# A change to a kernel

A Trainium2 kernel in raw Bass. Each change is traced through the code before it is run; then its result is given, and at the end why.

## The inputs

From the reference program:

~~~python
D_MODEL = 2048
BATCH = 1
SEQ = 256
DEPTH = 1
CTX_LEN = 256
GRID_W = 64
HEAD_DIM = 128
DA_HEADS = 8
DA_HALF = HEAD_DIM // 2
MLA_HEADS = 8
MLA_NOPE = 128
MLA_ROPE = 64
MLA_V = 128
Q_RANK = 384
KV_RANK = 256
ROPE_DIM = 64
ROPE_BASE = 10000.0
D_FF = 5632
CONV_W = 3
N_MOD = 6
EPS = 1e-6
Q_BLOCK = 128
DA_WIDTH = DA_HEADS * HEAD_DIM
MLA_WIDTH = MLA_HEADS * MLA_V
MIX_WIDTH = DA_WIDTH + MLA_WIDTH
MLA_QK = MLA_NOPE + MLA_ROPE
IN_WIDTH = 3 * DA_WIDTH + Q_RANK + KV_RANK + MLA_ROPE
DA_SCALE = 1.0 / math.sqrt(DA_HALF)
MLA_SCALE = 1.0 / math.sqrt(MLA_QK)
DEPTH_2 = 2
DN_QK_HEADS = 8
DN_V_HEADS = 16
DN_DK = 128
DN_DV = 128
DN_CONV = 4
DN_CHUNK = 64
SW_HEADS = 8
SW_PATTERNS = ((128, 1), (512, 4), (2048, 16))
SW_GROUPS = 3
SW_BLOCK = 128
ROPE_THETA = 500000.0
ROPE_DIM_2 = HEAD_DIM // 4
SC_WIDTH = 3072
SC_CONV = 3
A_Q = DN_QK_HEADS * DN_DK
A_K = DN_QK_HEADS * DN_DK
A_V = DN_V_HEADS * DN_DV
A_Z = A_V
B_Q = SW_GROUPS * SW_HEADS * HEAD_DIM
B_Z = B_V
def setup_inputs(seed=0):
    out = dict(first_inputs(seed))
    for name, value in second_inputs(seed + 1).items():
        if name != "x":
            out[name + "_2"] = value
    return out
def setup_inputs(seed=0):
    import zlib
    import numpy as np
    out = dict(_drawn_inputs(seed))
    spreads = {}
    factors = {'norm1_w': 4.827,
     'q_norm_w': 8.0,
     'kv_norm_w': 8.0,
     'lambda_q1': 4.41,
     'lambda_q2': 64.0,
     'lambda_k2': 3.883,
     'subln_w': 3.724,
     'conv_b': 8.0,
     'norm2_w': 4.902}
    for name, (base, spread) in spreads.items():
        noise = np.random.default_rng([zlib.crc32(name.encode()), seed]).standard_normal(out[name].shape)
        drawn = base * np.exp(spread * noise) if base else spread * noise
        out[name] = __import__('jax').numpy.asarray(drawn.astype(out[name].dtype))
    for name, factor in factors.items():
        out[name] = (out[name] * factor).astype(out[name].dtype)
    return out
~~~

## The kernel

This version passes the check below. Parts that the changes do not touch are left out, as marked.

~~~python
import math
from contextlib import ExitStack
import numpy as np
import concourse.bass as bass
from concourse import mybir
F32 = mybir.dt.float32
F32R = mybir.dt.float32r
ALU = mybir.AluOpType
ACT = mybir.ActivationFunctionType
AX = mybir.AxisListType.X
P = 128
SEQ = 256
TILES = SEQ // P
D = 2048
KT = D // P
# ... lines 16 to 18 left out
RING = 4
EPS = 1e-6
HEADS = 8
# ... lines 22 to 51 left out
MIX_KT = 24
# ... lines 53 to 56 left out
ADA_COLS = D // CHUNK
# ... lines 58 to 67 left out
class Count:
    def __init__(self, engine, sem):
        self.engine, self.sem, self.n, self.loop_at = engine, sem, 0, None
    def begin(self, i, first, per_turn):
        self.loop_at = (i, first, per_turn, self.n)
    def end(self, last):
        i, first, per_turn, start = self.loop_at
# ... lines 75 to 88 left out
        self.p0, self.c0 = pieces, accs
# ... lines 90 to 94 left out
def build_program(nc, A, out):
    with ExitStack() as ctx:
        sems = {}
        def sem(name):
            if name not in sems:
                sems[name] = ctx.enter_context(nc.semaphore(name))
            return sems[name]
# ... lines 102 to 111 left out
        def region(start, end):
            pos = [start]
            def put(name, shape, dt=F32):
                t = place(name, shape, dt, at=pos[0])
                pos[0] += (int(np.prod(shape[1:])) * 4 + 31) // 32 * 32
                assert pos[0] <= end, (name, pos[0] - end)
                return t
            return put
        raw = [place(f"raw{s}", [P, GROUP, CHUNK]) for s in range(RING)]
        w_hi = [place(f"w_hi{s}", [P, GROUP, CHUNK], F32R) for s in range(RING)]
        w_lo = [place(f"w_lo{s}", [P, GROUP, CHUNK], F32R) for s in range(RING)]
        A0 = top[0]
        a_hi = place("a_hi", [P, KT, SEQ], F32R)
        a_lo = place("a_lo", [P, KT, SEQ], F32R)
        B0 = top[0]
        b_hi = place("b_hi", [P, MIX_KT, SEQ], F32R)
        b_lo = place("b_lo", [P, MIX_KT, SEQ], F32R)
# ... lines 129 to 141 left out
        condf = place("condf", [P, KT, 2])
# ... lines 143 to 146 left out
        C = {}
# ... lines 148 to 151 left out
        m1 = col[:, pos:pos + 2 * KT].rearrange("p (k j) -> p k j", j=2)
        sh1 = col[:, pos + 2 * KT:pos + 4 * KT].rearrange("p (k j) -> p k j", j=2)
        pos += 4 * KT
# ... lines 155 to 168 left out
        layer("wo", A["w_o"][0], 4, KT, 4)
        layer("up0", A["w_up"][0], 12, KT, 4)
        layer("down0", A["w_down"][0], 4, 24, 8, k0=0)
        layer("up1", A["w_up"][0], 10, KT, 4)
        layer("down1", A["w_down"][0], 4, 20, 8, k0=24)
        hyb = A["hyb_w_in_2"][0]
        for name, chunks in HYBRID:
            layer(name, hyb, chunks, KT, 4)
        layer("hout", A["hyb_w_out_2"][0], 4, 24, 8)
        layer("scin", A["sc_w_in_2"][0], 4 * SC_W // CHUNK, KT, 4)
# ... lines 179 to 181 left out
        MOD = dram("mod_rows", (2, ADA_COLS, CHUNK))
# ... lines 183 to 194 left out
        def load_piece(sp, L, p, kt, n_k, c_at, ncols=CHUNK, i=None, step=0):
            s = p % RING
            if p >= N_PROJ + RING or i is not None:
                sp.wait_ge(sem("lo_done"), at(p - RING + 1, i, step))
# ... lines 199 to 202 left out
        def load_chunk(sp, L, n, c_at, ncols=CHUNK, i=None, step=0, skip=0):
# ... lines 204 to 206 left out
        def split_hi(act, L, n, g, ncols=CHUNK, i=None, step=0):
            p, n_k = L.p0 + n * L.per + g, L.groups[g][1]
            s = p % RING
            act.wait_ge(sem(f"landed{s}"), at(16 * (p // RING + 1 - LAND0[s]), i, step * 16 // RING))
            act.wait_ge(sem("piece_used"), at(p - RING + 1, i, step))
            nc.scalar.activation(w_hi[s][:, 0:n_k, 0:ncols], raw[s][:, 0:n_k, 0:ncols], ACT.Copy
                                 ).then_inc(sem("hi_done"), 1)
        def split_lo(dve, L, n, g, ncols=CHUNK, i=None, step=0):
            p, n_k = L.p0 + n * L.per + g, L.groups[g][1]
            s = p % RING
# ... lines 217 to 220 left out
        def split_chunk(split, eng, L, n, ncols=CHUNK, i=None, step=0, hooks={}, skip=0):
            for g in range(L.per):
                if g in hooks:
                    hooks[g]()
                if g >= skip:
                    split(eng, L, n, g, ncols, i, step)
            if "end" in hooks:
                hooks["end"]()
# ... lines 229 to 233 left out
        def matmul_chunk(pe, L, n, c, acts, ncols=CHUNK, i=None, step=0, cstep=0, hooks={}, by_tile=False):
            for j in range(len(acts)):
                wait_acc_free(pe, c + j, i, cstep)
            tail = L.per - RING if by_tile else L.per
            for g, (kt0, n_k) in enumerate(L.groups[:tail]):
                if g in hooks:
                    hooks[g]()
                p = L.p0 + n * L.per + g
                s = p % RING
                pe.wait_ge(sem("lo_done"), at(p + 1, i, step))
                for k in range(n_k):
                    kt = kt0 + k
                    for j, (hi, lo) in enumerate(acts):
                        for t in range(TILES):
                            o = ps[:, acc_pair(c + j) + t, 0:ncols]
                            h, l = hi(kt, t), lo(kt, t)
                            nc.tensor.matmul(o, h, w_hi[s][:, k, 0:ncols], start=kt == 0, stop=False)
                            nc.tensor.matmul(o, h, w_lo[s][:, k, 0:ncols], start=False, stop=False)
                            last = nc.tensor.matmul(o, l, w_hi[s][:, k, 0:ncols], start=False,
                                                    stop=kt == L.groups[-1][0] + L.groups[-1][1] - 1)
                last.then_inc(sem("piece_used"), 1)
            if by_tile:
                hi, lo = acts[0]
                for t in range(TILES):
                    for g, (kt0, n_k) in enumerate(L.groups[tail:]):
                        p = L.p0 + n * L.per + tail + g
                        s = p % RING
                        pe.wait_ge(sem("lo_done"), p + 1)
                        for kt in range(kt0, kt0 + n_k):
                            o = ps[:, acc_pair(c) + t, 0:ncols]
                            h, l, k = hi(kt, t), lo(kt, t), kt - kt0
                            nc.tensor.matmul(o, h, w_hi[s][:, k, 0:ncols], start=kt == 0, stop=False)
                            nc.tensor.matmul(o, h, w_lo[s][:, k, 0:ncols], start=False, stop=False)
                            last = nc.tensor.matmul(o, l, w_hi[s][:, k, 0:ncols], start=False,
                                                    stop=kt == L.groups[-1][0] + L.groups[-1][1] - 1)
                        if t == 1:
                            last.then_inc(sem("piece_used"), 1)
                    if t == 0:
                        last.then_inc(sem("tile_done"), 1)
# ... lines 273 to 280 stand in the diff
            eng.wait_ge(sem("piece_used"), at(L.p0 + (n + 1) * L.per, i, step))
        def tile_of(buf, first=0):
            return lambda kt, t: buf[:, first + kt, t * P:(t + 1) * P]
        RAW_PROJ = 2
        LAND0 = [N_PROJ // RING - N_PROJ // RAW_PROJ] * RAW_PROJ + [N_PROJ // RING] * (RING - RAW_PROJ)
        N_FIRST = N_ADA * RING
        ADA_RING = 5
        LATE_ORDER = tuple(part * ADA_COLS + c for part in (3, 4, 2) for c in range(ADA_COLS))
        N_LATE = len(LATE_ORDER)
        UNITS = KT // 2
# ... lines 291 to 295 left out
        W0 = base + RING * GROUP * CHUNK * 4
        PIECE_BYTES = GROUP * CHUNK * 4
        BH, BL = B0 + KT * SEQ * 4, B0 + (MIX_KT + KT) * SEQ * 4
# ... lines 299 to 304 left out
        condr = put_l("condr", [P, KT, 2])
# ... lines 306 to 308 left out
        z_x = place("z_x", [P, KT, SEQ], at=A0 + KT * SEQ * 4)
        z_c = place("z_c", [P, KT, SEQ], at=B0 + MIX_KT * SEQ * 4)
        def ada_load(sp, n):
            if n >= ADA_RING:
                sp.wait_ge(sem("ada_used"), n - ADA_RING + 1)
            sp.dma_start(ada_ring[n % ADA_RING][:], A["pack_ada"][ADA_ORDER[n // RING], n % RING]
# ... lines 315 to 333 left out
        def ada_first(pe, n):
            M, g = n // RING, n % RING
# ... lines 336 to 341 left out
            for k in range(GROUP):
                last = nc.tensor.matmul(ps[32 * k:32 * k + 2, 4 + M % 2, :], condf[:, g * GROUP + k, :],
                                        ada_ring[n % ADA_RING][:, k, :], start=g == 0, stop=g == RING - 1)
# ... lines 345 to 354 left out
        def ada_copy(dve, M):
            dve.wait_ge(sem("ada_used"), RING * (M + 1))
# ... lines 357 to 359 left out
        def ada_out(dve, chain, M):
            part, c = divmod(ADA_ORDER[M], ADA_COLS)
# ... lines 362 to 396 left out
        def h_split(j):
            of_ctx, kt = z_place(j)
            return (b_hi if of_ctx else a_hi)[:, kt:kt + 2, :], (b_lo if of_ctx else a_lo)[:, kt:kt + 2, :]
        def h_form(dve, j):
            of_ctx, kt = z_place(j)
            dve.wait_ge(sem("z_done"), j + 1)
            if j >= 2:
                dve.wait_ge(sem("flip_lo"), j - 1)
# ... lines 405 to 408 left out
        def h_low(dve, j):
            hi, lo = h_split(j)
            dve.wait_ge(sem("flip_hi"), j + 1)
            nc.vector.tensor_tensor(lo, tmp_f(j), hi.bitcast(F32), ALU.subtract).then_inc(sem("flip_lo"), 1)
# ... lines 413 to 415 left out
        def ada_pe(pe):
# ... lines 417 to 419 left out
            for n in range(N_FIRST):
# ... lines 421 to 424 left out
                if n % RING == 0 and n:
                    ada_total(pe, n // RING - 1)
# ... lines 427 to 432 left out
        def ada_act(act):
# ... lines 434 to 449 left out
            for j in range(11, KT):
# ... lines 451 to 463 left out
        def x_again(sp):
            sp.wait_ge(sem("flip_t"), KT)
            for t in range(TILES):
                sp.dma_start(X[:, t, :], A["x"][0, t * P:(t + 1) * P, :]).then_inc(sem("x_in"), 16)
        def ada_dve(dve, chain):
# ... lines 469 to 507 left out
            forms(12, KT)
        NORMS = ("n1", "n1c", "n2", "n3", "fn", "n4", "ln")
        SQUARES = {"n2": 8, "n3": 16, "n4": 8, "ln": 8}
        X_PARTS = {"n2": 2, "n3": 7, "n4": 2, "ln": 3}
        DIAGS = ("n1", "n1c", "n2", "n3", "n4")
        FLIPS = {"h": KT, "lat": 7, "mix": KT // 2, "n2": KT // 2, "n3": KT // 2,
                 "mix2": MIX_KT // 2, "n4": KT // 2}
        FLIP_BANKS = {"mix": 4, "n3": 2, "mix2": 2, "n4": 2}
        def flips_before(name):
            return sum(list(FLIPS.values())[:list(FLIPS).index(name)])
        def copies_before(name):
            return sum(FLIPS[k] for k in list(FLIPS)[:list(FLIPS).index(name)] if k not in FLIP_BANKS)
        def wait_rms(eng, name):
            eng.wait_ge(sem("norm_rms"), NORMS.index(name) + 1)
        def wait_diag(eng, name):
            eng.wait_ge(sem("norm_diag"), DIAGS.index(name) + 1)
        def wait_flipped(eng, name):
            eng.wait_ge(sem("flip_lo"), flips_before(name) + FLIPS[name])
        def squares_until(name, k):
            return TILES * 2 + sum(list(SQUARES.values())[:list(SQUARES).index(name)]) + k
        def x_part_until(name, k):
            return sum(list(X_PARTS.values())[:list(X_PARTS).index(name)]) + k
# ... lines 530 to 536 left out
        def x_squares(act, name, L, n, tiles=range(TILES)):
            c = L.c0 + n
            for t in tiles:
                if n == 3 and t == 0:
                    act.wait_ge(sem("x_part"), x_part_until(name, 1))
                else:
                    act.wait_ge(sem(f"acc_free{c % 2}"), c // 2 + 1)
                square_part(act, name, x_cols(n, t), n, t, 2 * n + t)
        def sum_parts(dve, name, s_at, squares, group=0):
            dve.wait_ge(sem("norm_ss"), squares_until(name, squares))
            nc.vector.reduce_sum(stat[:, s_at:s_at + TILES], part[:, 8 * group:8 * group + 8].rearrange("p (t n) -> p t n", t=TILES),
                                 AX).then_inc(sem("x_part"), 1)
# ... lines 549 to 554 left out
        def norm_stats_act(act, name, srcs, n_ch, s_at):
            for t, src in enumerate(srcs):
                nc.scalar.activation(sq_scratch(n_ch), src, ACT.Square, accum_out=stat[:, s_at + t:s_at + t + 1]
                                     ).then_inc(sem("norm_ss"), 1)
                act.wait_ge(sem("norm_ss"), TILES * NORMS.index(name) + t + 1)
# ... lines 560 to 564 left out
        def norm_diag_dve(dve, name, n, s_at, chain, diag=diag):
            wait_rms(dve, name)
            chain.done(nc.vector.reciprocal(stat[:, s_at:s_at + n], stat[:, s_at:s_at + n]))
            for t in range(n):
                last = nc.vector.tensor_scalar(diag[:, t, :], ident[:], stat[:, s_at + t:s_at + t + 1], None, ALU.mult)
            last.then_inc(sem("norm_diag"), 1)
        def flip_bank(name, j):
            return 6 if name == "mix2" and j < 2 else 4 + j % FLIP_BANKS.get(name, 2)
        def flip_pair(pe, name, src, right, j):
            n_banks = FLIP_BANKS[name] if name in FLIP_BANKS else 2
# ... lines 575 to 580 stand in the diff
                pe.wait_ge(sem("flip_f"), copies_before(name) + j - 1)
            for k in range(2):
                for t in range(TILES):
                    last = flip(ps[:, flip_bank(name, j), (k * TILES + t) * P:(k * TILES + t + 1) * P], src(2 * j + k, t), right(t))
            last.then_inc(sem("flip_t"), 1)
        def norm_factor_dve(dve, name, s_at, chain):
# ... lines 587 to 597 left out
        EARLY_HI = {2: {7: (0, 1)}, 3: {3: (2, 3), "end": (4, 5)}}
        EARLY_LO = {2: {7: (0, 1)}, 3: {4: (2, 3), "end": (4, 5)}}
# ... lines 600 to 605 left out
        def early_lo(dve, name, first, n):
            return {g: (lambda pairs=pairs: flip_lo(dve, name, pairs, c_of("norm_w_2", first), a_hi, a_lo))
                    for g, pairs in EARLY_LO.get(n, {}).items()}
        def x_hooks(pe, name, before, L):
            def ready(g):
# ... lines 611 to 613 left out
                pe.wait_ge(sem("flip_lo"), flips_before(name) + (kt + n_k + 1) // 2)
# ... lines 615 to 619 left out
        def flip_hooks(pe, L, name, src, right, first_wait, ready=None, first=0):
# ... lines 621 to 631 left out
            def before(g):
# ... lines 633 to 635 left out
                pe.wait_ge(sem("flip_lo"), flips_before(name) + pairs_for(g))
            return {g: (lambda g=g: before(g)) for g in range(L.per)}
        def flip_dve(dve, name, n_pairs, scale, shift, hi, lo, hooks={}):
            m = flips_before(name)
            def low(j):
                dve.wait_ge(sem("flip_hi"), m + j + 1)
                nc.vector.tensor_tensor(lo[:, 2 * j:2 * j + 2, :], tmp_f(j), hi[:, 2 * j:2 * j + 2, :].bitcast(F32),
                                        ALU.subtract).then_inc(sem("flip_lo"), 1)
            for j in range(n_pairs):
# ... lines 645 to 647 left out
                if j >= 2:
                    dve.wait_ge(sem("flip_lo"), m + j - 1)
# ... lines 650 to 663 left out
        def flip_hi(act, name, pairs, scale, hi):
            for j in pairs:
                act.wait_ge(sem("flip_t"), flips_before(name) + j + 1)
                for k in [slice(0, 2)] if name in ("mix", "mix2") else [slice(0, 1), slice(1, 2)]:
# ... lines 668 to 670 left out
        def flip_lo(dve, name, pairs, scale, hi, lo):
            for j in pairs:
                dve.wait_ge(sem("flip_hi"), flips_before(name) + j + 1)
                for k in [slice(0, 2)] if name in ("mix", "mix2") else [slice(0, 1), slice(1, 2)]:
                    kt = slice(2 * j + k.start, 2 * j + k.stop)
                    last = nc.vector.scalar_tensor_tensor(lo[:, kt, :], flipped_pair(name, j)[:, k, :], scale(kt.start),
                                                          hi[:, kt, :].bitcast(F32), ALU.mult, ALU.subtract)
                last.then_inc(sem("flip_lo"), 1)
# ... lines 679 to 684 left out
        mix_scale = lambda kt: C["subln_w"] if kt < HEADS else 1.0
        mix2_scale = lambda kt: C["dn_norm_w_2"] if kt < DN_V else 1.0
        def c_of(name, first=0):
# ... lines 688 to 703 left out
        GROUPS = {"in": k_groups(KT, 4), "lat_q": k_groups(KT, 4), "lat_kv": k_groups(KT, 4), "uk": [(0, KV_RANK // P)],
# ... lines 705 to 743 left out
        def proj_sp(sp):
# ... lines 745 to 747 left out
            for p in range(3, N_PROJ):
                if p + RAW_PROJ < N_PROJ:
                    proj_load(sp, p + RAW_PROJ)
                if p in ATT_FIRST:
                    att_first_sp(sp, ATT_FIRST.index(p))
# ... lines 753 to 761 left out
        def proj_hi(act, p):
            _, n_k, ncols = piece(p)
            s = p % RING
            if p == 2:
                act.wait_ge(sem("flip_t"), KT)
# ... lines 767 to 769 left out
            if p >= RING:
                act.wait_ge(sem("piece_used"), p - RING + 1)
            nc.scalar.activation(w_hi[s][:, 0:n_k, 0:ncols], raw[p % RAW_PROJ][:, 0:n_k, 0:ncols], ACT.Copy
                                 ).then_inc(sem("hi_done"), 1)
        def proj_lo(dve, p):
            _, n_k, ncols = piece(p)
            s = p % RING
            if p == 2:
                dve.wait_ge(sem("flip_t"), KT)
# ... lines 779 to 854 left out
        def lat_low(dve, m):
            dve.wait_ge(sem("flip_hi"), LAT0 + m + 1)
            nc.vector.tensor_tensor(lat_lo[m][:], lat_f[m % 2][:], lat_hi[m][:].bitcast(F32), ALU.subtract
                                    ).then_inc(sem("flip_lo"), 1)
        def lat_evict(dve, ms):
            for k, m in enumerate(ms):
                _, name, r = lat_source(m, 0)
                dve.wait_ge(sem("flip_t"), LAT0 + ms[-1] + 1)
                if m >= 2:
                    dve.wait_ge(sem("flip_lo"), LAT0 + m - 1)
# ... lines 865 to 899 left out
        def late_total(pe, M):
            pe.wait_ge(sem("late_used"), UNITS * (M + 1))
            part, c = divmod(LATE_ORDER[M], ADA_COLS)
            if part == 2:
                last = nc.tensor.matmul(ps[0:CT, 7, :], sel4[:, c, :], run[M % 2][:], start=c == 0, stop=c == ADA_COLS - 1)
# ... lines 905 to 910 left out
        def late_out(dve, chain, M):
            part, c = divmod(LATE_ORDER[M], ADA_COLS)
            kt = slice(c * CT, (c + 1) * CT)
            if part == 2 and c < ADA_COLS - 1:
# ... lines 915 to 922 left out
            if part == 4 and c == ADA_COLS - 1:
                dve.wait_ge(sem("cols_out"), N_ADA + M + 1)
                chain.done(nc.vector.scalar_tensor_tensor(C["m2"], C["s2"], 1.0, C["norm2_w"], ALU.add, ALU.mult))
        def gate_out(dve, which, bank):
            dve.wait_ge(sem("gate_b_in"), 16 * (which + 1))
            nc.vector.tensor_tensor(gate_rows[which][0:CT, :], ps[0:CT, bank, :], gate_bias[which][0:CT, :],
                                    ALU.add).then_inc(sem("gate_row"), 1)
        def late_store(act, which):
            act.wait_ge(sem("gate_row"), which + 1)
            act.dma_start(MOD[which], gate_rows[which][0:CT, :]).then_inc(sem("mod_stored"), 16)
        def proj_dve(dve, chain):
            dve.wait_ge(sem("flip_lo"), KT)
# ... lines 935 to 951 left out
        def tile_list(tiles, first, k0=0):
            return lambda kt, t: tiles[first + kt][:, t * P:(t + 1) * P]
        def proj_acts(kind):
# ... lines 955 to 958 left out
            return [(tile_of(a_hi), tile_of(a_lo)), (tile_of(b_hi), tile_of(b_lo))]
        def proj_piece(pe, p, steps=None):
# ... lines 961 to 965 left out
            if steps is None or 0 in steps:
# ... lines 967 to 974 left out
                if j in (K0, QL):
                    pe.wait_ge(sem("flip_lo"), 4 * (g + 1))
                if kind in SHORT:
                    pe.wait_ge(sem("flip_lo"), LAT0 + 7)
                pe.wait_ge(sem("lo_done"), p + 1)
            s = p % RING
# ... lines 981 to 1022 left out
        WO = layers["wo"]
# ... lines 1024 to 1029 left out
        def att_load_qk(eng, h, i=None):
            par = h % 2
            if h < HEADS:
                w = head_col(h, i, HD)
                w = w if i is None else eng.snap(w)
                srcs = (PROJ[SEQ:2 * SEQ, bass.ds(w, HD)], PROJ[:, OFF_K:][:, bass.ds(w, HD)])
                dsts = (q_in[par][:, :, 0:HD], k_in[par][:])
            else:
                wq, wk = head_col(h - HEADS, i, NOPE + ROPE), head_col(h - HEADS, i, NOPE + VD)
                if i is not None:
                    wq, wk = eng.snap(wq), eng.snap(wk)
                srcs = (PQ[:, bass.ds(wq, NOPE + ROPE)], PKV[:, bass.ds(wk, NOPE)])
                dsts = (q_in[par][:], k_in[par][:])
            for d, s_ in zip(dsts, srcs):
                eng.dma_start(d, tok(s_)).then_inc(sem(f"at_qk_in{par}"), 16)
        def att_load_v(sp, h, i=None):
            if h < HEADS:
                w = head_col(h, i, HD)
                src = PROJ[:, OFF_V:][:, bass.ds(w if i is None else sp.snap(w), HD)]
            else:
                w = head_col(h - HEADS, i, NOPE + VD)
                src = PKV[:, NOPE:][:, bass.ds(w if i is None else sp.snap(w), VD)]
            if h >= 2:
# ... lines 1053 to 1059 stand in the diff
                return raw[kt % RING][:].rearrange("p k n -> p (k n)")
            return g2_row[kt % 2][:]
        def g2_load(sp, kt):
            if kt == 0:
                sp.wait_ge(sem("mod_stored"), 16)
            if kt == G2_ATT:
                sp.wait_ge(sem("at_kT"), 2 * HEADS)
                sp.wait_ge(sem("at_roped"), 2 * HEADS)
            if kt >= G2_ATT + 2:
                sp.wait_ge(sem("late_used"), N_UNITS + kt - 1)
            elif RING <= kt < G2_ATT:
                sp.wait_ge(sem("late_used"), N_UNITS + kt - RING + 1)
            sp.dma_start(g2_slot(kt), A["w_ada"][0][kt * P:(kt + 1) * P, 5 * D:6 * D]).then_inc(sem(f"late_in{kt % RING}"), 16)
        def g2_add(dve, kt, c):
            cols = slice(c * CHUNK, (c + 1) * CHUNK)
            w, cs, acc = g2_slot(kt)[:, cols], condf[:, kt, 0:1], g2_run[:, cols]
            if c == 0:
                dve.wait_ge(sem(f"late_in{kt % RING}"), 16 * (N_UNITS // RING + kt // RING + 1))
                if kt:
                    dve.wait_ge(sem("late_used"), N_UNITS + kt)
            if kt == 0:
                last = nc.vector.tensor_scalar(acc, w, cs, None, ALU.mult)
            else:
                last = nc.vector.scalar_tensor_tensor(acc, w, cs, acc, ALU.mult, ALU.add)
            if c == ADA_COLS - 1:
                last.then_inc(sem("late_used"), 1)
        def g2_total(pe):
            pe.wait_ge(sem("late_used"), N_UNITS + KT)
            for c in range(ADA_COLS):
                last = nc.tensor.matmul(ps[0:CT, 5, :], sel4[:, c, :], g2_run[:, c * CHUNK:(c + 1) * CHUNK], start=c == 0,
                                        stop=c == ADA_COLS - 1)
# ... lines 1091 to 1106 left out
        def all_stored(eng):
            eng.wait_ge(sem("stored_x"), 16 * X_STORED[-1])
            eng.wait_ge(sem("stored_c"), 16 * C_STORED[-1])
        def att_sp(sp):
# ... lines 1111 to 1113 left out
            for kt in range(4):
                g2_load(sp, kt)
            gate_bias_load(sp, 1)
            x_again(sp)
            loaded = RING
            for h in range(2, 2 * HEADS):
# ... lines 1120 to 1122 left out
                while loaded < G2_ATT and loaded < g2_rows(2 * h - 2) + RING:
                    g2_load(sp, loaded)
                    loaded += 1
            for kt in range(loaded, G2_ATT):
                g2_load(sp, kt)
            for g, (kt, n_k) in enumerate(WO.groups):
                sp.wait_ge(sem("late_used"), N_UNITS + G2_ATT - RING + g + 1)
                load_piece(sp, WO, WO.p0 + g, kt, n_k, 0)
            for kt in range(G2_ATT, G2_ATT + 2):
                g2_load(sp, kt)
        def rotate(chain, name, parts, i=None):
# ... lines 1134 to 1151 left out
        def att_rope(pool, chain, h, i=None):
# ... lines 1153 to 1240 left out
        def over_heads(eng, emit, chain=None, per=0):
            for first in (0, HEADS):
                emit(first)
                with eng.Fori(0, 3) as i:
# ... lines 1245 to 1248 left out
                    if chain:
                        chain.end(3)
                emit(first + 7)
        def att_pe(pe):
# ... lines 1253 to 1255 left out
            pe.wait_ge(sem("gate_row"), 1)
# ... lines 1257 to 1326 left out
        def att_max(dve, chain, u, i=None):
# ... lines 1328 to 1335 left out
        def att_weights(dve, chain, u, i=None):
# ... lines 1337 to 1348 left out
                dve.wait_ge(sem("at_wflip"), ev2(u - 1, i))
            nc.vector.scalar_tensor_tensor(wt[par][:], ex[par][:, 1, :], mx[par][:, 7:8], ex[par][:, 0, :], ALU.mult, ALU.add
                                           ).then_inc(sem("at_w"), 1)
        def att_out(dve, u, i=None):
            h, t = u // 2, u % 2
# ... lines 1354 to 1360 stand in the diff
        def g2_adds(dve, u):
            first = sum(G2_ADDS[:u])
            for n in range(first, first + G2_ADDS[u]):
                g2_add(dve, n // ADA_COLS, n % ADA_COLS)
        def lambda_dve(dve, chain):
# ... lines 1366 to 1421 left out
        def residual(dve, chain, L, n, m, scaled=False):
            c = L.c0 + n
            chunk_done(dve, L, n)
            dve.wait_ge(sem(f"gate_in{m % 2}"), 16 * (m // 2 + 1))
            g = gate[m % 2][:].unsqueeze(1).to_broadcast([P, TILES, CHUNK])
            nc.vector.tensor_tensor(gated[:], ps[:, acc_pair(c):acc_pair(c) + 2, :], g, ALU.mult
                                    ).then_inc(sem("res_mul"), 1)
            dve.wait_ge(sem("res_mul"), m + 1)
            if m == 0:
                dve.wait_ge(sem("x_in"), 16 * 2 * TILES)
            cols = slice(n * CHUNK, (n + 1) * CHUNK)
            nc.vector.tensor_tensor(X[:, :, cols], X[:, :, cols], gated[:], ALU.add
                                    ).then_inc(sem(f"acc_free{c % 2}"), 1)
            if scaled:
                dve.wait_ge(sem(f"acc_free{c % 2}"), c // 2 + 1)
                scale_part(dve, n, slice(0, TILES))
        def residual_tile(dve, chain, L, m, t, scaled=False):
            n = 3
            c = L.c0 + n
            tile_done(dve, L, n, t)
            if t == 0:
                dve.wait_ge(sem(f"gate_in{m % 2}"), 16 * (m // 2 + 1))
                chain.done(nc.vector.tensor_tensor(gated[:, t], ps[:, acc_pair(c) + t, :], gate[m % 2][:], ALU.mult))
            else:
                nc.vector.tensor_tensor(gated[:, t], ps[:, acc_pair(c) + t, :], gate[m % 2][:], ALU.mult
                                        ).then_inc(sem("res_mul"), 1)
                dve.wait_ge(sem("res_mul"), m + 1)
            last = nc.vector.tensor_tensor(x_cols(n, t), x_cols(n, t), gated[:, t], ALU.add)
            if t == 1:
                last.then_inc(sem(f"acc_free{c % 2}"), 1)
                if scaled:
                    dve.wait_ge(sem(f"acc_free{c % 2}"), c // 2 + 1)
            elif scaled:
                chain.done(last)
            else:
                last.then_inc(sem("x_part"), 1)
            if scaled:
                scale_part(dve, n, slice(t, t + 1))
        fw_g = [place(f"fw_g{i}", [P, D // 2], at=b + 4 * SEQ * 4) for i, b in enumerate((BH, BL))]
        xg = stg[1]
        def scale_sp(sp):
            chunk_done(sp, DOWN[0], 3)
# ... lines 1464 to 1483 left out
        def plain_squares(act, n):
            c = DOWN[1].c0 + n
# ... lines 1486 to 1488 left out
        mix = (tile_of(b_hi), tile_of(b_lo))
        hx = (tile_of(a_hi), tile_of(a_lo))
        def wo_sp(sp):
            sp.wait_ge(sem("at_dve"), 3)
            for n in range(4):
# ... lines 1494 to 1504 stand in the diff
                split(eng, L, 0, g, w)
        def wo_act(act):
            for n in range(4):
                hooks = {"end": lambda: x_squares(act, "n2", WO, n - 1)} if n else {
                    "end": lambda: flip_hi(act, "mix", (4, 5), mix_scale, b_hi)}
                if n == 1:
                    hooks[1] = lambda: flip_hi(act, "mix", (6, 7), mix_scale, b_hi)
                split_chunk(split_hi, act, WO, n, skip=3 if n == 0 else 0, hooks=hooks)
# ... lines 1513 to 1525 stand in the diff
        for L in UP:
            assert L.c0 % 2 == 0
        ff = tmp[:].rearrange("p a (k s) -> p (a k) s", s=SEQ)
        def ff_pair(q, j):
            return j + (UP[0].chunks // 2 if q else 0)
# ... lines 1531 to 1559 left out
        def up_conv(dve, chain, q, j, i=None):
# ... lines 1561 to 1591 left out
        def up_hi(act, q, j, i=None):
            if j == 0 and i is None and q == 1:
                chunk_done(act, DOWN[0], 3)
            act.wait_ge(sem("ff_mul"), at(ff_pair(q, j) + 1, i, 1))
            nc.scalar.activation(b_tiles(b_hi, j, i), ff, ACT.Copy).then_inc(sem("ff_hi"), 1)
        def up_lo(dve, q, j, i=None):
            dve.wait_ge(sem("ff_hi"), at(ff_pair(q, j) + 1, i, 1))
            nc.vector.tensor_tensor(b_tiles(b_lo, j, i), ff, b_tiles(b_hi, j, i).bitcast(F32), ALU.subtract
                                    ).then_inc(sem("ff_lo"), 1)
        def up_pe(pe, q, hooks={}):
# ... lines 1602 to 1604 left out
            with pe.Fori(1, L.chunks // 2) as i:
                kw = dict(i=i, step=2 * L.per, cstep=2)
                matmul_chunk(pe, L, 0, L.c0, [hx], hooks={2: lambda: up_flip(pe, q, -2, i), "end": lambda: up_flip(pe, q, -1, i)}, **kw)
# ... lines 1608 to 1618 left out
        def up_dve(dve, chain, q, skip, first_hooks={}):
# ... lines 1620 to 1622 left out
            with dve.Fori(1, L.chunks // 2) as i:
                kw = dict(i=i, step=2 * L.per)
                chain.begin(i, 1, 2)
                split_chunk(split_lo, dve, L, 0, hooks={"end": lambda: up_conv(dve, chain, q, -1, i)}, **kw)
                split_chunk(split_lo, dve, L, 1, hooks={2: lambda: up_mul(dve, q, -1, i), "end": lambda: up_lo(dve, q, -1, i)}, **kw)
                chain.end(L.chunks // 2)
        def down_pe(pe, q):
            L, U = DOWN[q], UP[q]
# ... lines 1631 to 1637 left out
            for n in range(4):
                hooks = {first: own_inputs} if n == 0 else early_pe(pe, "n3", L, n) if q == 1 else {}
                matmul_chunk(pe, L, n, L.c0 + n, [mix], hooks=hooks, by_tile=q == 1 and n == 3)
        def down_act(act, q):
            L, U = DOWN[q], UP[q]
# ... lines 1643 to 1650 left out
        def down_dve(dve, chain, q):
            L, U = DOWN[q], UP[q]
# ... lines 1653 to 1655 left out
            for n in range(1, 4):
                split_chunk(split_lo, dve, L, n, hooks={3: lambda: residual(dve, chain, L, n - 1, 4 + 4 * q + n - 1, scaled=q == 1),
                                                        **(early_lo(dve, "n3", 0, n) if q == 1 else {})})
        def down_sp(sp, q):
            L = DOWN[q]
# ... lines 1661 to 1667 left out
        def final_sp(sp):
            chunk_done(sp, DOWN[1], 3)
# ... lines 1670 to 1680 left out
        CV, GT, HO = (layers[n] for n in ("conv0", "gates", "hout"))
        SI, SO = layers["scin"], layers["scout"]
        HYB = [(layers[name], n) for name, chunks in HYBRID for n in range(chunks)]
        HYB_NAMES = [name for name, chunks in HYBRID for n in range(chunks)]
        S_GT = HYB_NAMES.index("gates")
# ... lines 1686 to 1704 left out
        def wait_stored(eng, s):
            for par in range(2):
                eng.wait_ge(sem(f"hy_stored{par}"), stored_by(par, s))
# ... lines 1708 to 1782 left out
        def cv_flip(pe, s):
            n = CONV_AT.index(s)
            freed, count = acc_freed(s)
            pe.wait_ge(freed, count)
# ... lines 1787 to 1816 left out
        def cv_silu(act, s):
            act.wait_ge(sem("cv_conv"), CONV_AT.index(s) + 1)
# ... lines 1819 to 1828 left out
        def cv_out(dve, s):
            dve.wait_ge(sem("cv_back"), CONV_AT.index(s) + 1)
# ... lines 1831 to 1844 left out
        def raw_store(act, s):
# ... lines 1846 to 1850 left out
            freed, count = acc_freed(s)
# ... lines 1852 to 1855 left out
            act.wait_ge(freed, count)
# ... lines 1857 to 1984 left out
            nc.scalar.activation(G["sp"][:], G["t0"][:], ACT.Ln, bias=1.0).then_inc(sem("g_act"), 1)
# ... lines 1986 to 2047 left out
            chain.done(nc.vector.scalar_tensor_tensor(G["sp"][:], G["z"][:], 0.0, G["sp"][:], ALU.max, ALU.add))
# ... lines 2049 to 2279 left out
        def joint_sp(sp):
            sp.wait_ge(sem("piece_used"), HO.p0 - 2)
# ... lines 2282 to 2286 left out
            sp.wait_ge(sem("piece_used"), HO.p0 - 1)
            sp.dma_start(sw_mask[:], A["const_sw_mask"]).then_inc(sem("sw_mask_in"), 16)
            sp.wait_ge(sem("piece_used"), HO.p0)
# ... lines 2290 to 2309 left out
        def dl_scale(pool, h):
# ... lines 2311 to 2323 left out
            if h == 2:
                pool.wait_ge(sem("piece_used"), HO.p0)
# ... lines 2326 to 2474 left out
        def joint_pe(pe):
            for fill in FIRST_FILLS[2:4]:
                fill_pe(pe, fill)
            for s in (N_HYB - 2, N_HYB - 1):
                freed, count = acc_freed(s)
                pe.wait_ge(freed, count)
# ... lines 2481 to 2620 left out
        def sw_mask_max(dve, chain, u, between=lambda: None):
# ... lines 2622 to 2651 left out
        def joint_dve(dve, chain):
# ... lines 2653 to 2655 left out
            for s in range(SLOTS):
# ... lines 2657 to 2659 left out
                if s == 0:
                    dve.wait_ge(sem("piece_used"), HO.p0)
# ... lines 2662 to 2718 left out
        def plain_pe(pe, L, skip_wait=None):
            for n in range(4):
                hooks = skip_wait if n == 0 and skip_wait else early_pe(pe, "n4", L, n) if L is HO else {}
                matmul_chunk(pe, L, n, L.c0 + n, [mix], hooks=hooks, by_tile=n == 3)
        def plain_sp(sp, L, skip=0):
# ... lines 2724 to 2730 left out
        def plain_act(act, L, skip, norm, hooks={}):
# ... lines 2732 to 2739 left out
        def plain_dve(dve, L, skip, hooks={}):
# ... lines 2741 to 2790 left out
        def sc_flip(pe, i, first=False):
# ... lines 2792 to 2808 left out
        def sc_hi(act, i):
            act.wait_ge(sem("sc_mul"), i)
            nc.scalar.activation(b_hi[:, bass.ds(i * CT - CT, CT), :], ff, ACT.Copy).then_inc(sem("sc_hi"), 1)
        def sc_lo(dve, i):
            dve.wait_ge(sem("sc_hi"), i)
            nc.vector.tensor_tensor(b_lo[:, bass.ds(i * CT - CT, CT), :], ff, b_hi[:, bass.ds(i * CT - CT, CT), :].bitcast(F32),
# ... lines 2815 to 2826 left out
        def sc_dve(dve, chain):
            def turn(i, first_skip=0):
                kw = dict(i=i, step=SB)
                split_chunk(split_lo, dve, SI, 0, skip=first_skip, hooks={} if i is None else {"end": lambda: sc_bz(dve, i)}, **kw)
# ... lines 2831 to 2837 left out
            with dve.Fori(1, N_SC) as i:
                chain.begin(i, 1, 3)
                turn(i)
                chain.end(N_SC)
# ... lines 2842 to 2857 left out
        def sc_last_pe(pe):
# ... lines 2859 to 2862 left out
            first = next(g for g, (kt, n) in enumerate(SO.groups) if kt + n > (N_SC - 1) * CT)
            plain_pe(pe, SO, {first: own_inputs})
# ... lines 2865 to 2876 left out
        def last_dve(dve, chain):
            for t in range(TILES):
                plain_residual_tile(dve, SO, t)
# ... lines 2880 to 2882 left out
                dve.wait_ge(sem("norm_rms"), NORMS.index("ln") + 1 + t)
# ... lines 2884 to 2892 left out
        def _(sp):
# ... lines 2894 to 2907 left out
            plain_sp(sp, HO, RING)
            sc_sp(sp)
            plain_sp(sp, SO)
# ... lines 2911 to 2920 left out
        def _(act):
            ada_act(act)
            proj_act(act)
            att_act(act)
            for g in range(3):
                presplit(split_hi, act, WO, g, g + 1)
# ... lines 2927 to 2934 stand in the diff
            act.wait_ge(sem("mod_stored"), 32)
            up_act(act, 0, 3)
            down_act(act, 0)
            up_act(act, 1, 0)
            down_act(act, 1)
# ... lines 2940 to 2948 left out
            plain_act(act, HO, 3, "n4", mix2_hi(act))
            x_squares(act, "n4", HO, 3, [0])
            presplit(split_hi, act, SI)
            x_squares(act, "n4", HO, 3, [1])
# ... lines 2953 to 2955 left out
            plain_act(act, SO, 0, "ln", {3: lambda: sc_z(act, N_SC), 4: lambda: sc_hi(act, N_SC)})
            for t in range(TILES):
                x_squares(act, "ln", SO, 3, [t])
                root_act(act, "ln", 2 + t, 18 + t, 1)
        @block.vector
        def _(dve):
            chain = Count(dve, sem("dve_chain"))
            ada_dve(dve, chain)
            proj_dve(dve, chain)
            att_dve(dve, chain)
            for g in range(3):
                presplit(split_lo, dve, WO, g, g + 1)
# ... lines 2968 to 2980 stand in the diff
            up_dve(dve, chain, 1, 0, first_hooks={3: lambda: residual(dve, chain, DOWN[0], 3, 7)})
            chain.done(nc.vector.tensor_tensor(C["norm_w_2"][:, 0:KT], C["norm_w_2"][:, 0:KT], C["final_w"], ALU.mult))
            down_dve(dve, chain, 1)
            residual_tile(dve, chain, DOWN[1], 11, 0, scaled=True)
            presplit(split_lo, dve, CV, 0, 1)
            residual_tile(dve, chain, DOWN[1], 11, 1, scaled=True)
            sum_parts(dve, "n3", 14, 14)
            norm_factor_dve(dve, "n3", 14, chain)
            presplit(split_lo, dve, CV, 1)
            sum_parts(dve, "n3", 12, 16, 1)
            flip_lo(dve, "n3", LATE_PAIRS, c_of("norm_w_2"), a_hi, a_lo)
            hyb_dve(dve, chain)
            joint_dve(dve, chain)
            plain_dve(dve, HO, 3, mix2_lo(dve))
            plain_residual_tile(dve, HO, 0)
            presplit(split_lo, dve, SI, 0, 1)
            plain_residual_tile(dve, HO, 1)
            sum_parts(dve, "n4", 16, 8)
            norm_factor_dve(dve, "n4", 16, chain)
            presplit(split_lo, dve, SI, 1)
            flip_lo(dve, "n4", LATE_PAIRS, c_of("norm_w_2", 16), a_hi, a_lo)
            sc_dve(dve, chain)
            plain_dve(dve, SO, 0, {3: lambda: (sc_bz(dve, N_SC), sc_conv(dve, chain, N_SC)), 4: lambda: sc_lo(dve, N_SC)})
            last_dve(dve, chain)
        @block.tensor
        def _(pe):
# ... lines 3007 to 3009 left out
            wo_pe(pe, flip_hooks(pe, WO, "mix", lambda kt, t: o_all[:, t, kt * P:(kt + 1) * P], lambda t: ident[:],
                                 lambda: (pe.wait_ge(sem("at_dve"), 4), pe.wait_ge(sem("at_o"), 4 * HEADS))))
            up_pe(pe, 0, flip_hooks(pe, UP[0], "n2", x_at, lambda t: diag[:, t, :], lambda: wait_diag(pe, "n2")))
# ... lines 3013 to 3015 left out
            hyb_pe(pe, x_hooks(pe, "n3", DOWN[1], CV))
            joint_pe(pe)
            plain_pe(pe, HO, mix2_hooks(pe))
            sc_pe(pe, x_hooks(pe, "n4", HO, SI))
# ... lines 3020 to 3050 left out
def packed(inputs):
# ... lines 3052 to 3058 left out
    ada = np.asarray(inputs["w_ada"])[0].reshape(RING, GROUP, P, N_MOD * D // CHUNK, CHUNK).transpose(3, 0, 2, 1, 4)
# ... lines 3060 to 3073 left out
~~~

## The check

Each version is built for the chip and then run in the instruction-level simulator with its race detector on. The run must end, and the outputs must be finite and agree with the reference within bounds. A version can fail by a data race, a semaphore race, a deadlock, NaN or inf, wrong values, a read of memory that it has not written, or a refusal by the build. The simulator fills memory that was never written with NaN and refuses most reads of bytes that still belong to an earlier tile.

## Change 1, to the kernel above

~~~diff
--- before.py
+++ after.py
@@ -273,8 +273,8 @@
             if "end" in hooks:
                 hooks["end"]()
         def tile_done(eng, L, n, t):
-            if t == 0 and L is not WO:
-                eng.wait_ge(sem("tile_done"), 1 + (DOWN[1], HO, SO).index(L))
+            if t == 0:
+                eng.wait_ge(sem("tile_done"), 1 + (WO, DOWN[1], HO, SO).index(L))
             else:
                 chunk_done(eng, L, n)
         def chunk_done(eng, L, n, i=None, step=0):
@@ -575,6 +575,8 @@
             flip = nc.tensor.transpose if name != "n2" else (lambda o, x, r: nc.tensor.matmul(o, x, r, start=True, stop=True))
             if j >= n_banks and name in FLIP_BANKS:
                 pe.wait_ge(sem("flip_lo"), flips_before(name) + j - n_banks + 1)
+            if name == "n2" and j == 1:
+                pe.wait_ge(sem("gate_row"), 2)
             elif name == "mix2" and j == 1:
                 pe.wait_ge(sem("flip_lo"), flips_before(name) + 1)
             elif j >= n_banks:
@@ -1053,7 +1055,8 @@
                 sp.wait_ge(sem("at_pv"), ev2(2 * (h - 1), i))
             sp.dma_start(v_in[h % 2][:], tok(src)).then_inc(sem(f"at_v_in{h % 2}"), 16)
         g2_run = put_a("g2_run", [P, D])
-        G2_ATT = KT // 2
+        G2_ATT = RING
+        G2_WO = (KT - G2_ATT) // 4
         g2_row = [place(f"g2_row{i}", [P, D], at=b) for i, b in enumerate((BH, BL))]
         def g2_slot(kt):
             if kt < G2_ATT:
@@ -1354,7 +1357,7 @@
             dve.wait_ge(sem("at_pv"), ev2(u + 1, i))
             dst = o_all[:, t, bass.ds(head_col(h, i, HD), HD)]
             nc.vector.tensor_scalar(dst, ps[:, 7, 0:HD], mx[t][:, 6:7], None, ALU.mult).then_inc(sem("at_o"), 1)
-        G2_ADDS = [0] * (2 * HEADS) + [2] * (2 * HEADS)
+        G2_ADDS = [0] * (2 * HEADS) + [2] * HEADS + [0] * HEADS
         assert sum(G2_ADDS) == ADA_COLS * G2_ATT
         def g2_rows(u):
             return sum(G2_ADDS[:u + 1]) // ADA_COLS
@@ -1494,11 +1497,13 @@
                 gate_load(sp, n, 0, n)
                 for g, (kt, n_k) in enumerate(WO.groups if n else ()):
                     load_piece(sp, WO, WO.p0 + n * WO.per + g, kt, n_k, n * CHUNK)
-                    if g % 2:
-                        g2_load(sp, G2_ATT + 2 * n + g // 2)
+                    if g:
+                        g2_load(sp, G2_ATT + G2_WO * n + g - 1)
+                if n == 0:
+                    g2_load(sp, G2_ATT + 2)
         def wo_pe(pe, hooks):
             for n in range(4):
-                matmul_chunk(pe, WO, n, WO.c0 + n, [mix], hooks=hooks if n == 0 else {})
+                matmul_chunk(pe, WO, n, WO.c0 + n, [mix], hooks=hooks if n == 0 else {}, by_tile=n == 3)
             g2_total(pe)
         def presplit(split, eng, L, first=0, n=3, w=CHUNK):
             for g in range(first, n):
@@ -1513,13 +1518,13 @@
             root_table(act, 0)
         def wo_dve(dve, chain):
             for n in range(4):
-                def adds(first, count=2):
+                def adds(first, count=G2_WO):
                     for a in range(first, first + count):
-                        g2_add(dve, G2_ATT + 2 * n + a // ADA_COLS, a % ADA_COLS)
-                hooks = {1: lambda: adds(0), 2: lambda: adds(2), 3: lambda: (residual(dve, chain, WO, n - 1, n - 1), adds(4)),
-                         "end": lambda: adds(6)} if n else {
+                        g2_add(dve, G2_ATT + G2_WO * n + a // ADA_COLS, a % ADA_COLS)
+                hooks = {1: lambda: adds(0), 2: lambda: adds(3), 3: lambda: (residual(dve, chain, WO, n - 1, n - 1), adds(6)),
+                         "end": lambda: adds(9)} if n else {
                     "end": lambda: (flip_lo(dve, "mix", (4, 5), mix_scale, b_hi, b_lo), adds(0, 4),
-                                    flip_lo(dve, "mix", (6, 7), mix_scale, b_hi, b_lo), adds(4, 4))}
+                                    flip_lo(dve, "mix", (6, 7), mix_scale, b_hi, b_lo), adds(4, 8))}
                 split_chunk(split_lo, dve, WO, n, hooks=hooks, skip=3 if n == 0 else 0)
         UP = [layers["up0"], layers["up1"]]
         DOWN = [layers["down0"], layers["down1"]]
@@ -2927,8 +2932,9 @@
                 if g < 2:
                     flip_hi(act, "mix", (2 * g, 2 * g + 1), mix_scale, b_hi)
             wo_act(act)
+            x_squares(act, "n2", WO, 3, [0])
             presplit(split_hi, act, UP[0])
-            x_squares(act, "n2", WO, 3)
+            x_squares(act, "n2", WO, 3, [1])
             root_act(act, "n2", 2, 10)
             late_store(act, 1)
             flip_act(act, "n2", KT // 2, a_hi)
@@ -2968,13 +2974,13 @@
                 if g < 2:
                     flip_lo(dve, "mix", (2 * g, 2 * g + 1), mix_scale, b_hi, b_lo)
             wo_dve(dve, chain)
+            residual_tile(dve, chain, WO, 3, 0)
             presplit(split_lo, dve, UP[0], 0, 2)
-            residual_tile(dve, chain, WO, 3, 0)
             residual_tile(dve, chain, WO, 3, 1)
+            sum_parts(dve, "n2", 10, 8)
+            norm_diag_dve(dve, "n2", TILES, 10, chain)
             dve.wait_ge(sem("msum"), N_ADA + N_LATE + 1)
             gate_out(dve, 1, 5)
-            sum_parts(dve, "n2", 10, 8)
-            norm_diag_dve(dve, "n2", TILES, 10, chain)
             flip_dve(dve, "n2", KT // 2, c_of("m2"), c_of("sh2"), a_hi, a_lo, {4: lambda: presplit(split_lo, dve, UP[0], 2)})
             up_dve(dve, chain, 0, 3)
             down_dve(dve, chain, 0)
~~~

### Trace

**Step 1. The hunks in order.**
- `tile_done`: `WO` now waits on `tile_done` for t = 0, and the index tuple gains `WO` in front.
- `flip_pair`: a new `if name == "n2" and j == 1` waits on `gate_row` 2. The `elif` lines that followed the first `if` now hang on this new one. Semaphores `flip_lo`, `flip_f`, `gate_row`; banks 4 to 7.
- `G2_ATT` goes from 8 to 4 (`RING`); `G2_WO = 3` is new. `raw` slots, `g2_row`, `late_in*`, `late_used`.
- `G2_ADDS`: 2 adds per unit for u = 16..23 only.
- `wo_sp`: gate rows load at g = 1..3, plus row 6 after n = 0. `wo_pe`: `by_tile=n == 3`.
- `wo_dve`: three rows of adds per chunk.
- ACT: the squares of chunk 3 are split around the presplit of `UP[0]`.
- DVE: `residual_tile` 0 moves ahead of the presplit; `sum_parts` and `norm_diag_dve` move ahead of `gate_out(dve, 1, 5)`.

**Step 2. The `tile_done` numbers.** PE increments `tile_done` once for each `by_tile` chunk, at t = 0. In program order the chunks are `WO` n = 3, `DOWN[1]` n = 3, `HO` n = 3, `SO` n = 3. The tuple `(WO, DOWN[1], HO, SO)` gives 1, 2, 3, 4, which agrees.

**Step 3. `WO` by tile.** `WO` has 4 groups, so `tail = L.per - RING` = 0 and the first loop is empty. For t = 0 PE waits on `lo_done` of all four pieces, and they are released with `piece_used` during t = 1. All four pieces fit in the four slots, so no load is needed in between. Hooks for n = 3 are `{}`, so none is skipped. This closes.

**Step 4. Row counts in the attention part.** `sum(G2_ADDS)` = 2 × 8 = 16, and `ADA_COLS * G2_ATT` = 4 × 4 = 16, so the assert holds. `att_sp` loads rows 0 to 3, then `loaded` = 4 and both row loops are empty. The `WO` pieces wait on `late_used` of `N_UNITS + g + 1`, which means rows 0..g are consumed before their `raw` slots are overwritten if the piece slots line up with the row slots; the left-out `WO.p0` decides that alignment, and the change does not touch it. Rows 4 and 5 follow; row 4 waits on `at_kT` and `at_roped` as row 8 did.

**Step 5. Row counts in the `WO` part.** `wo_sp` loads row 6 after n = 0. For n = 1 it loads 4 + 3 + (0, 1, 2) = 7, 8, 9; n = 2 gives 10, 11, 12; n = 3 gives 13, 14, 15. All rows appear once. DVE adds for n = 0: `adds(0, 4)` is row 4 and `adds(4, 8)` is rows 5 and 6. For n = 1 the starts 0, 3, 6, 9 with three adds each cover rows 7, 8, 9.

Could SP and DVE block each other here? Row 9 waits on `late_used` of `N_UNITS + 8`, so row 7 must be done. Its fourth add is a = 3, in hook 2. Row 9 is first needed at a = 8, in hook 3, and SP has issued piece g = 3 before it waits. No cycle arises. Row 9's slot, `g2_row[1]`, was used by row 7, so the reuse is ordered by the same wait.

**Step 6. Bank 5 and the moved `gate_out`.** With `norm_diag` raised earlier, PE may start the n2 flips before DVE has read bank 5 in `gate_out`. The n2 banks are `4 + j % 2`, so j = 0 uses bank 4 and j = 1 uses bank 5. The new wait on `gate_row` 2 holds j = 1 until the `gate_out` read completes, and `gate_out` needs nothing from the flips. The PSUM bank hazard that the Trainium skill describes on its PSUM page is closed here.

**Step 7. The other arms of `flip_pair`.** Before, the lines were one chain: `if j >= n_banks and name in FLIP_BANKS`, `elif name == "mix2" and j == 1`, `elif j >= n_banks`. The last arm was reached only by names outside `FLIP_BANKS`. Now the first `if` stands alone, and the second chain ends in
`elif j >= n_banks:` `pe.wait_ge(sem("flip_f"), copies_before(name) + j - 1)`.

Does a name in `FLIP_BANKS` now reach that arm? For `mix`, `n_banks` = 4 and `FLIPS["mix"]` = 8, so j runs to 7. At j = 4 the first `if` waits on `flip_lo` of `flips_before("mix") + 1`. Then `name == "n2"` is false, `name == "mix2"` is false, and `j >= n_banks` is true. PE therefore also waits on `flip_f`.

**Step 8. Can that wait be met?** `copies_before("mix")` sums the names before it that are not in `FLIP_BANKS`: h 16 and lat 7, giving 23. At j = 4 the target is 23 + 3 = 26. The count of `flip_f` rises once per copied pair for h, lat and n2; the increments stand in left-out lines, but `copies_before` and the n2 wait at j = 2 (23 + 1 for one n2 copy) fix 23 as the value after lat. The `mix` pairs are not copied: `flip_hi` and `flip_lo` take `flipped_pair` and raise `flip_hi` and `flip_lo`.

So 24, 25 and 26 can come only from n2 copies in `flip_dve(dve, "n2", ...)`. That call follows `wo_dve`, whose "end" hook for n = 0 runs `flip_lo(dve, "mix", (4, 5), ...)`. That waits on `flip_hi` of pair 4, ACT's `flip_hi` waits on `flip_t` of pair 4, and `flip_t` is raised by the very PE flip that is waiting. The n2 flips also come later on PE, in `up_pe` after `wo_pe`. The cycle is closed on every schedule.

**Step 9. Is the call really reached?** `wo_pe` is given `flip_hooks(pe, WO, "mix", ...)`. Its lines that call `flip_pair` are left out, but the `"mix"` entry in `FLIP_BANKS` and the signature with `src` and `right` leave `flip_pair` as the emitter of these flips. ACT and DVE wait on pairs 4 to 7 of `mix`, so these pairs have to be emitted.

**Step 10. Remaining places.** In the chunk 3 epilogue, `residual_tile` t = 0 raises `x_part`, and `x_squares` for t = 0 waits on `x_part_until("n2", 1)`; t = 1 waits on `acc_free`. ACT's order (squares 0, presplit, squares 1) matches DVE's. The later `mix2` and `n4` flips meet the same extra wait, but `mix` comes first.

**Step 11. Weighing.** The row schedule, the tile numbers and bank 5 all close. The regrouped `elif` does not: PE waits at `mix` pair 4 for `flip_f` 26 with only 23 available. The forecast is that PE, ACT, DVE and then SP stop in the output projection, and the run ends as a deadlock before any wrong value can be compared.

Verdict before the run: it deadlocks (chance of passing: 4 in 100).

### Result

The version deadlocked.

~~~text
DeadlockException: Deadlock detected!
simulate(): machine quiescent with 17 timeline(s) still parked — deadlock:
  Core 0: ACT waits for PE, PE waits for DVE, DVE waits for ACT.
  The program has branches, so an instruction said to be still to come may never run.
  Core 0: ACT is stuck at I-2911 (Activation, kernel.py:670): flip_t (Sem129) is 27 and must be >= 28. PE I-11301 (Matmult, kernel.py:586) would add 1, but comes 3 instructions after I-11298, where PE is stuck; 39 more instructions would add to it.
  Core 0: PE is stuck at I-11298 (Matmult, kernel.py:586): fl
~~~

## Trying a fix

Step 8 found this fault. ACT's `flip_t` at 27 is 23 plus `mix` pairs 0 to 3, and 28 is pair 4. PE's own line is cut; it likely names `flip_f` 26. The plain `if` for `n2` split the chain.

~~~diff
--- before.py
+++ after.py
@@ -576,5 +576,5 @@
             if j >= n_banks and name in FLIP_BANKS:
                 pe.wait_ge(sem("flip_lo"), flips_before(name) + j - n_banks + 1)
-            if name == "n2" and j == 1:
+            elif name == "n2" and j == 1:
                 pe.wait_ge(sem("gate_row"), 2)
             elif name == "mix2" and j == 1:
~~~

One chain again gives `mix`, `n3`, `mix2` and `n4` only their `flip_lo` waits, while `n2`, outside `FLIP_BANKS`, still waits on `gate_row` 2 at j = 1 and on `flip_f` from j = 2. Row and tile counts close. The remaining risk is `g2_row`: rows 4 and 5 may now land once the adds of unit 23 are done, and a left-out attention buffer could share those bytes. Their waits on `at_kT` and `at_roped` likely cover it. Chance of passing: 88 in 100.

The patched version passed the check.

The pass confirms that the `elif` cures the deadlock in the simulator; the patched version was not run on a chip. It adds no order and gives up no part of the change: `n2` keeps its wait on `gate_row` 2 at j = 1. The forecast's worry about a left-out buffer under `g2_row` was a guess at left-out lines; no race was reported there, but no run tested the smaller `G2_ATT` alone.

## Why change 1 failed

The rule is Python's binding of `elif`, seen in the code: an `elif` belongs to the chain of the nearest `if` above it at the same indentation. Before the change, the first condition took every name in `FLIP_BANKS` once j reached `n_banks`, so the arm `elif j >= n_banks:` was left to names whose pairs are copied and counted in `flip_f`. That exclusion was the only protection. A chip would hang too: the Trainium skill's page "Debugging Trainium Hangs" lists unsatisfiable semaphore waits as a cause (not run).

The trace in hindsight. Steps 7 and 8 decided it, and both hold.

Step 8 leans on left-out `flip_f` increments and on a left-out `flipped_pair`, step 9 on left-out lines of `flip_hooks`; the trace says so for the increments and for step 9. Step 10 lists `mix2` and `n4` but omits `n3`, which meets the extra wait too. That SP stops as well, in step 11, is not in the printed message.

The pass of the patched version, with the other hunks unchanged, bears out for the simulator the row schedule, `tile_done` numbers and bank 5 order of steps 2 to 6, taken together.

To carry over. When a new `if` is inserted into an `if`/`elif` chain that emits waits, list for each name and index which arms it now reaches, and count whether every newly reached wait can be met before the work that depends on it.
